# A change to a kernel

A Trainium2 kernel in Tile. Each change is traced through the code before it is run; then its result is given, and at the end why.

## The inputs

From the reference program:

~~~python
D_MODEL = 1024
BATCH = 1
SEQ = 256
DEPTH = 2
N_EVEN = (DEPTH + 1) // 2
N_ODD = DEPTH // 2
DN_ALPHA = (2.0 * DEPTH) ** 0.25
DN_BETA = (8.0 * DEPTH) ** -0.25
LN_EPS = 1e-5
NEG = -1e30
Q_BLOCK = 128
GM_WIDTH = D_MODEL // 2
GM_GROUPS = 4
GM_GROUP_DIM = GM_WIDTH // GM_GROUPS
GM_CHUNK = 128
MLA_HEADS = 8
MLA_NOPE = 64
MLA_ROPE = 32
MLA_V = 64
MLA_Q_RANK = D_MODEL // 4
MLA_KV_RANK = D_MODEL // 8
ROPE_BASE = 10000.0
AB_IN = 2 * GM_WIDTH + MLA_Q_RANK + MLA_KV_RANK + MLA_ROPE
AB_MIX = GM_WIDTH + MLA_HEADS * MLA_V
AB_SPLITS = (GM_WIDTH, 2 * GM_WIDTH, 2 * GM_WIDTH + MLA_Q_RANK,
             2 * GM_WIDTH + MLA_Q_RANK + MLA_KV_RANK)
NSA_HEADS = 16
NSA_GROUPS = 2
NSA_HPG = NSA_HEADS // NSA_GROUPS
NSA_DH = 64
NSA_CMP_LEN = 32
NSA_CMP_STRIDE = 16
NSA_CMP_HIDDEN = 256
NSA_SEL_LEN = 64
NSA_TOPK = 8
NSA_SEL_QBLOCK = 64
NSA_WINDOW = 512
NSA_BRANCHES = 3
NSA_KV = NSA_GROUPS * NSA_DH
C_MIX = NSA_HEADS * NSA_DH
NSA_FORCE = 1e4
MOE_GROUPS = 4
~~~

The reference program's inputs, by name, type and shape:

~~~text
x: float32 [1, 256, 1024]
positions: int32 [1, 256]
ab_w_in: float32 [1, 1024, 1440]
ab_gm_ln_g: float32 [1, 512]
ab_gm_ln_b: float32 [1, 512]
ab_gm_ws: float32 [1, 4, 128, 128]
ab_gm_bs: float32 [1, 4, 128]
ab_mla_q_norm: float32 [1, 256]
ab_mla_kv_norm: float32 [1, 128]
ab_mla_w_uq: float32 [1, 256, 768]
ab_mla_w_uk: float32 [1, 128, 512]
ab_mla_w_uv: float32 [1, 128, 512]
ab_w_o: float32 [1, 1024, 1024]
c_w_in: float32 [1, 1024, 1840]
c_cmp_pos: float32 [1, 2, 32, 64]
c_w_ck1: float32 [1, 2048, 256]
c_w_ck2: float32 [1, 256, 64]
c_w_cv1: float32 [1, 2048, 256]
c_w_cv2: float32 [1, 256, 64]
c_gate_b: float32 [1, 48]
c_w_o: float32 [1, 1024, 1024]
moe_w_rg: float32 [2, 1024, 4]
moe_b_rg: float32 [2, 4]
moe_w_re: float32 [2, 1024, 32]
moe_b_re: float32 [2, 32]
moe_w_gate: float32 [2, 32, 1024, 256]
moe_w_up: float32 [2, 32, 1024, 256]
moe_w_down: float32 [2, 32, 256, 1024]
ln1_g: float32 [2, 1024]
ln1_b: float32 [2, 1024]
ln2_g: float32 [2, 1024]
ln2_b: float32 [2, 1024]
~~~

## The kernel

This version passes the check below. Parts that the changes do not touch are left out, as marked.

~~~python
import math
from contextlib import ExitStack
from functools import partial
import numpy as np
import concourse.bass as bass
import concourse.tile as tile
from concourse import mybir
from concourse.masks import make_identity
F32 = mybir.dt.float32
F32R = mybir.dt.float32r
BF16 = mybir.dt.bfloat16
I32 = mybir.dt.int32
AF = mybir.ActivationFunctionType
ALU = mybir.AluOpType
AX = mybir.AxisListType.X
PSUM = bass.MemoryType.PSUM
SEQ, D = 256, 1024
ALPHA = float(4.0 ** 0.25)
EPS = 1e-5
NEG = -1e30
KC = D // 128
HEADS0, NOPE, ROPE = 8, 64, 32
SCALE0 = float((NOPE + ROPE) ** -0.5)
SCALE1 = 0.125
NBLK = 15
GELU_A = math.sqrt(0.044715)
GELU_B = math.sqrt(2.0 / math.pi)
NQ = 8
NR = 40
RING = 21
# ... lines 31 to 38 stand in the diff
         + [(f"WO{i}", 2048) for i in range(4)],
         [("KVC", 2048), ("NAT0", 1216), ("NAT1", 1472), ("KSW", 2048), ("CK0", 2048), ("CK1", 2048), ("CV0", 2048),
          ("CV1", 2048)] + [(f"Q{i}", 2048) for i in range(4)] + [(f"WO{i}", 2048) for i in range(4)])
ORDER = ("A0 P xTl P P A1 P V0 V1 U0 P U1 P xTh yTh P X P qT UQ UKV Z kT Y SG WO1 P yTl P P M M M WO3 P WO2 M  "
         "M M WO0 M M M P M M M P M P M P M M",
         "NAT1 P P NAT0 P KSW xTl xTh P P KVC P Q0 P P X Z P QA Y Q1 P P P CK0 CK1 CV1 CV0 Q2 P P QB Q3 M P M  "
         "M WO0 P M P M M WO2 M M P WO1 M WO3 M M P M M P M M M M M")
WARM = (4, 0)
W1 = (7, 0)
AUTO = (6, 7)
PV = (1,)
WP = ()
POOL = ((1, 3), (9, 10))
PLAN = dict(p=[-4.8, 1.9, 5.2, 7.3, 10.0, 15.9, 18.9, 24.2, 28.5, 36.3, 40.5, 46.0], spl=2.6, pq=0.65,
            nat=8.5, blk=[6.0, 15.5], cmp=[15.1, 17.1], key=10.2,
            net=[20.0, 20.4, 22.1, 22.5, 24.6, 25.1, 26.5], qe=2.4,
            cm=[[29.1, 30.3, 31.3, 32.3], [54.8, 55.7, 55.8, 58.4]],
            b=[22.2, 28.0, 35.7, 43.1, 50.6, 57.9, 63.5, 73.7], s=[-1.7, 0.0, 1.5], hi=1.1, ex=1.1, we=2.3,
# ... lines 57 to 71 stand in the diff
        for n in range(NBLK):
# ... lines 73 to 78 stand in the diff
    c[:, C_FRQ] = np.tile(freq, 8)
    for r in (0, 64):
        c[r:r + 32, C_FRQ + 1] = 0.25
        c[r:r + 32, C_FRQ + 2] = math.pi / 2
        c[r:r + 64, C_FRQ + 3] = 1.0
        c[r + 32:r + 48, C_FRQ + 3] = -1.0
    mask = np.where(p[:, None] >= p[None, :], 0.0, NEG)
    return c, np.concatenate([p[:, None] < p[None, :], mask], 1).astype(np.float32)
class Ring:
    def __init__(self, pool, nc, size):
        self.pool, self.nc = pool, nc
        self.items, self.tiles, self.at = [], {}, 0
        self.places = list(range(size))
    def add(self, key, src=None, cols=2048, dtype=F32):
        self.items.append((key, src, cols, dtype))
    def pump(self, upto=None):
        while self.at < len(self.items) and self.places and (upto is None or self.at < upto):
            key, src, cols, dtype = self.items[self.at]
            place = self.places.pop(0)
            t = self.pool.tile([128, 2048], dtype, name=f"ring{self.at}", tag=f"ring{place}", bufs=1)
# ... lines 99 to 104 left out
    def renew(self, key, dtype):
        place = self.tiles[key][1]
        self.renewed = getattr(self, "renewed", 0) + 1
        t = self.pool.tile([128, 2048], dtype, name=f"renewed{self.renewed}", tag=f"ring{place}", bufs=1)
        self.tiles[key] = (t, place)
    def free(self, *keys):
        self.places += [self.tiles[key][1] for key in keys]
        self.pump()
def trunk(ctx, tc, a, out):
    nc = tc.nc
    consts = ctx.enter_context(tc.tile_pool(name="consts", bufs=1))
    ringp = ctx.enter_context(tc.tile_pool(name="ring", bufs=1))
    work = ctx.enter_context(tc.tile_pool(name="work", bufs=1))
    psum = ctx.enter_context(tc.tile_pool(name="psum", bufs=1, space=PSUM))
    V, S, G, T = nc.vector, nc.scalar, nc.gpsimd, nc.tensor
    cnt = [0]
    def nm(p):
        cnt[0] += 1
        return f"{p}_{cnt[0]}"
    def w4(dt=F32):
        return work.tile([128, 1024], dt, name=nm("w4"), tag="w4", bufs=2)
    def p2(dt=F32):
        return work.tile([128, 512], dt, name=nm("p2"), tag="p2", bufs=BUFS[0])
# ... lines 128 to 131 left out
    def sm(n):
        size = 18 if n <= 18 else 64
        return work.tile([128, size], F32, name=nm("sm"), tag=f"s{size}", bufs={18: SM[0], 64: SM[1]}[size])[:, :n]
    def k1(dt=F32):
        return work.tile([128, 256], dt, name=nm("k1"), tag="k1", bufs=BUFS[1])
    def ps(tag):
        bufs = {"A": 2, "S": 2, "T": 2, "O": 1, "C": 1}[tag]
        return psum.tile([128, 512], F32, name=nm("ps" + tag), tag=tag, bufs=bufs)
    def mm(o, lhsT, rhs, start, stop):
        T.matmul(o, lhsT, rhs, start=start, stop=stop, skip_group_check=True)
    x = consts.tile([128, 2, D], F32, name="x")
    cst = consts.tile([128, C_END], F32, name="cst")
    tri = k1()
    posi = k1(I32)[:, 0:128]
# ... lines 146 to 150 left out
    ring = Ring(ringp, nc, RING)
    m0, m1, moe = a["m0"], a["m1"], a["moe"]
    pairs = [0, 0]
    def add(layer, names):
        slots = {n: (i, c) for i, (n, c) in enumerate(SLOTS[layer])}
        pre = 0
        for e in names.split():
# ... lines 158 to 165 left out
            elif e in slots:
                i, c = slots[e]
# ... lines 168 to 170 left out
        add_moe(layer, pre, 12 * len(QUADS[layer]))
        ring.add(("R", layer))
    def add_moe(l, lo, hi):
        for i in range(lo, hi):
            q = QUADS[l][i // 12]
            ring.add((l, q, i % 12), moe[l, q, i % 12])
    for l in range(2):
        add(l, ORDER[l])
    def load_router(l):
        wr[0] = work.tile([128, KC, NR], F32, name=f"wr{l}", tag="wr", bufs=1)
        nc.sync.dma_start(wr[0], a["wr"][l].rearrange("p (k n) -> p k n", k=KC))
    def first_loads():
# ... lines 183 to 189 left out
        dma(cst, a["cst"])
# ... lines 191 to 197 left out
    ident = consts.tile([128, 128], F32, name="ident")
# ... lines 199 to 207 left out
    def first_constants():
        make_identity(nc, ident)
        V.tensor_copy(idb, ident)
    def more_constants():
# ... lines 212 to 216 left out
        V.tensor_scalar(aident, ident, ALPHA, None, op0=ALU.mult)
        V.tensor_copy(maskb, tri[:, 128:256])
        V.tensor_copy(trib, tri[:, 0:128])
    def bcast_rows(o, row, n):
        for i in range(n):
            mm(o[:, i * 128:(i + 1) * 128], ident[:, row + i:row + i + 1].to_broadcast([128, 128]), vec, i == 0, True)
    def rsqrt(v, eps, scale=None):
        n = v.shape[-1]
        t, r = sm(n), sm(n)
        if scale is None:
            V.tensor_scalar(t, v, eps, None, op0=ALU.add)
        else:
            V.tensor_scalar(t, v, scale, eps, op0=ALU.mult, op1=ALU.add)
        G.tensor_tensor(r, t, mhalf[:, :n], op=ALU.pow)
        return r
    HALF = [slice(0, 512), slice(512, 1024)]
    turns = [0]
    def split(src, n, small=False, sub=None):
        if small:
            w = []
            turns[0] += 1
            for h in range(n // 512):
                w.append([quarter(small - 1, turns[0] % 2 * 2 + i) for i in range(2)] if h else (p2(F32R), p2(F32R)))
                evac_split(*w[h], src[:, HALF[h]])
# ... lines 241 to 244 left out
        S.activation(hi, src, AF.Copy)
        (sub or V).tensor_tensor(lo, src, hi.bitcast(F32), op=ALU.subtract)
        return key, (hi, lo)
    def evac_split(hi, lo, src):
        S.activation(hi, src, AF.Copy)
        V.tensor_tensor(lo, src, hi.bitcast(F32), op=ALU.subtract)
# ... lines 251 to 254 left out
    def transpose_x(h, l, t, f):
        p = ps("T")
        for i in range(4):
            k = 4 * f + i
            T.transpose(p[:, i * 128:(i + 1) * 128], x[:, t, k * 128:(k + 1) * 128], ident)
        sl = (slice(None), slice(4 * f, 4 * f + 4), slice(t * 128, (t + 1) * 128))
        p = p.rearrange("p (k n) -> p k n", k=4)
        S.activation(h[sl], p, AF.Copy)
        return lambda: V.tensor_tensor(l[sl], p, h[sl].bitcast(F32), op=ALU.subtract)
    def warm(n, tag="T"):
        if n == 0:
            return
        p = ps(tag)
# ... lines 268 to 272 left out
    class Fill:
# ... lines 274 to 283 left out
        def rest(self):
# ... lines 285 to 287 left out
    class Splits:
# ... lines 289 to 294 left out
        def ahead(self):
            if self.at < len(self.parts):
                key, c0, n, last = self.parts[self.at]
                self.ready.append(split(ring.get(key)[:, c0:c0 + n], n, self.layer + 1 if self.at in self.small else 0, G if self.at in self.pool else V))
                if last:
                    ring.free(key)
# ... lines 301 to 306 left out
        def done(self):
            key = self.out.pop(0)
            if key is not None:
                ring.free(key)
    def gelu2(o, src, n, shape=None):
        b, c = p2()[:, :n], p2()[:, :n]
        S.activation(b, src, AF.Square, scale=GELU_A)
        V.scalar_tensor_tensor(c, b, 1.0, src, op0=ALU.add, op1=ALU.mult)
        S.activation(b, c, AF.Tanh, scale=GELU_B)
# ... lines 316 to 319 left out
    def stats(src, st=None):
        if st is None:
            st = sm(12).rearrange("p (h s) -> p h s", h=2)
            for h in range(2):
                V.bn_stats(st[:, h], src[h])
        mv = sm(2)
        V.bn_aggr(mv, st)
        return mv[:, 0:1], rsqrt(mv[:, 1:2], EPS)
    def gain_bias(l):
        o = ring.get(("R", l))
        for i in range(4):
            p = ps("T")
            bcast_rows(p, 32 * l + 16 + 4 * i, 4)
            S.activation(o[:, 512 * i:512 * i + 512], p, AF.Copy)
        return o[:, 0:1024], o[:, 1024:2048]
    def router_prep(l):
        w = wr[0]
        g, b = [col[:, P_LN + 16 * l + 8 * j:P_LN + 16 * l + 8 * j + 8, None].to_broadcast([128, KC, NR]) for j in range(2)]
        t = p2()
        wb, sums = t[:, 0:KC * NR].rearrange("p (k n) -> p k n", k=KC), t[:, KC * NR:(KC + 2) * NR]
        G.tensor_tensor(wb, w, b, op=ALU.mult)
        G.tensor_tensor(w, w, g, op=ALU.mult)
        for i, v in enumerate((wb, w)):
            V.tensor_reduce(sums[:, i * NR:(i + 1) * NR], v.rearrange("p k n -> p n k"), axis=AX, op=ALU.add)
        p = ps("C")
        mm(p[:, 0:2 * NR], oneh.to_broadcast([128, 128]), sums, True, False)
        mm(p[:, 0:NR], ident[:, V_RB + l:V_RB + l + 1].to_broadcast([128, 128]), vec[:, 0:NR], False, True)
        r = work.tile([128, 2, NR], F32, name=nm("rb"), tag="rb", bufs=2)
# ... lines 348 to 354 left out
    def project(l):
        acc = [[ps("A"), ps("A")], [ps("S"), ps("S")]]
        ks = WO_ORDER[l]
        ws = Splits([((f"WO{k // 2}", l), k % 2 * 1024, 1024, k ^ 1 in ks[:j]) for j, k in enumerate(ks)], 1, SMALL, layer=l)
        ys = [y_parts(l, k) for k in range(KC)]
        held = []
        def products(t, i):
            k = ks[i]
            if i == 0:
                for h in range(2):
                    mm(acc[t][h], aident, x[:, t, HALF[h]], True, False)
            y = [part[:, t * 128:(t + 1) * 128] for part in ys[k]]
            for h in range(2):
                w = held[i][h] if i in SMALL else [part[:, HALF[h]] for part in held[i]]
                mm3(acc[t][h], y, w, False, i == KC - 1)
# ... lines 370 to 376 left out
        return acc, step, products
    def close_mixer(l, rb, acc, step, products):
        nn, nm_ = [], []
        def raw(t):
            for h in range(2):
                S.activation(x[:, t, HALF[h]], acc[t][h], AF.Copy)
            return x[:, t], *stats(acc[t])
        def affine(h, of):
            p = ps("T")
            bcast_rows(p, 32 * l + 8 * of + 4 * h, 4)
            for t in range(2):
                xs = x[:, t, HALF[h]]
                V.tensor_tensor(xs, xs, p, op=(ALU.mult, ALU.add)[of])
        affines = [partial(affine, h, of) for h in range(2) for of in range(2)]
        def normalise(t):
            n, mean, r = nn[t]
            nmr = sm(1)
            V.scalar_tensor_tensor(nmr, mean, -1.0, r, op0=ALU.mult, op1=ALU.mult)
            nm_.append(nmr)
            for h in range(2):
                S.activation(n[:, HALF[h]], n[:, HALF[h]], AF.Identity, bias=nmr, scale=r)
        def scaled(t, o):
            r, nmr = nn[t][2], nm_[t]
            lb, lg = sm(NR), sm(NR)
# ... lines 401 to 403 left out
        for j in range(AUTO[l], KC):
# ... lines 405 to 408 left out
        products(1, KC - LAG)
        o0 = logits(l, xt)
        for i in range(KC - LAG + 1, KC):
            products(1, i)
        ring.free(*[(k, l) for k in (("yTh", "yTl"), ("QA", "QB"))[l]], ("X", l))
        w32 = work.tile([128, 2, 32], F32, name=nm("w32"), tag="w32", bufs=1)
        lg0 = scaled(0, o0)
        nn.append(raw(1))
        acc2 = [[ps("A"), ps("A")], [ps("S"), ps("S")]]
        for h in range(2):
            mm(acc2[0][h], zerob, idb[:, None, :].to_broadcast([128, 4, 128]), True, False)
        warm(2)
        xt = transposed(nn[1][0], True)
        selb = work.tile([128, 2, 32], BF16, name=nm("selb"), tag="selb", bufs=1)
        weights0 = route(lg0, 0, selb, w32)
        normalise(1)
        o1 = logits(l, xt)
        for h in range(2):
# ... lines 427 to 433 stand in the diff
        warm(W1[1])
        c = P_LN + 16 * l
        xg = halves_of(w4())
        gain = col[:, c:c + 8], col[:, c + 8:c + 16]
        second = pick(dd, xg, gain)
        def rest():
# ... lines 440 to 446 stand in the diff
        for i, (t, h) in enumerate(steps):
            for t1, h1 in steps[begun:i + ahead]:
                V.scalar_tensor_tensor(x[:, t1, HALF[h1]], acc[t1][h1], mr[t1][0], g[:, HALF[h1]], op0=ALU.subtract, op1=ALU.mult)
            begun = max(begun, i + ahead)
            if i == 0:
                mean, r = mr[1]
                rest, nmr = x[:, 1, HALF[1]], sm(1)
                V.scalar_tensor_tensor(nmr, mean, -1.0, r, op0=ALU.mult, op1=ALU.mult)
                S.activation(rest, acc[1][1], AF.Identity, bias=nmr, scale=r)
                G.tensor_tensor(rest, rest, g[:, HALF[1]], op=ALU.mult)
                G.tensor_tensor(rest, rest, b[:, HALF[1]], op=ALU.add)
            V.scalar_tensor_tensor(x[:, t, HALF[h]], x[:, t, HALF[h]], mr[t][1], b[:, HALF[h]], op0=ALU.mult, op1=ALU.add)
            after(t, h)
        after(1, 1)
    def rotary():
        cs = k1()
        ang, rr, rk_, pf, pr = [t[:, i:i + 128] for t in (p2(), p2()) for i in (0, 128, 256)][:5]
        G.tensor_copy(pf, posi)
        G.tensor_scalar(ang, pf, cst[:, C_FRQ:C_FRQ + 1], None, op0=ALU.mult)
        G.tensor_scalar(rr, ang, 1.0 / (2 * math.pi), cst[:, C_FRQ + 1:C_FRQ + 2], op0=ALU.mult, op1=ALU.add)
        G.tensor_scalar(rk_, rr, 12582912.0, None, op0=ALU.add)
        G.tensor_scalar(rr, rk_, 12582912.0, None, op0=ALU.subtract)
        c1 = 6.28125
        c2 = float((np.array([2 * math.pi - c1], np.float32).view(np.uint32) & np.uint32(0xFFFFF000)).view(np.float32)[0])
        c3 = float(np.float32(2 * math.pi - c1 - c2))
# ... lines 472 to 474 left out
        G.tensor_scalar(rk_, ang, cst[:, C_FRQ + 2:C_FRQ + 3], 3.1415925, op0=ALU.add, op1=ALU.min)
        G.tensor_scalar(rr, rk_, -3.1415925, None, op0=ALU.max)
        G.memset(cs[:64], 1.0)
        def sine():
            for h in range(2):
                r = slice(64 * h, 64 * h + 64)
                S.activation(cs[64:128, 128 * h:128 * h + 128], rr[r], AF.Sin, scale=cst[r, C_FRQ + 3:C_FRQ + 4])
        return cs, sine
    def natural_rotary(cs):
        pt = ps("T")
        for t in range(2):
            T.transpose(pt[:, t * 128:(t + 1) * 128], cs[:, t * 128:(t + 1) * 128], ident)
        csn = k1()
        S.activation(csn, pt[:, :256], AF.Copy)
        return csn
    def mixer0():
        def halves(keys, width, depth=1):
            return Splits([(key, f * 2 * width, 2 * width, f == 1) for key in keys for f in range(2)], depth)
        def natural(ws, width, o):
            for i in range(4):
                w = ws.next()
                for t in range(2):
                    for kk in range(2):
                        k = 2 * i + kk
                        mm3(o[t][:, :width], (xh[:, k, t * 128:(t + 1) * 128], xl[:, k, t * 128:(t + 1) * 128]),
                            (w[0][:, kk * width:(kk + 1) * width], w[1][:, kk * width:(kk + 1) * width]), k == 0, k == KC - 1)
                    yield
                ws.done()
        pa = [ps("S"), ps("S")]
        with tc.manual_schedule():
            first_loads()
            xh = ring.get(("xTh", 0)).rearrange("p (k n) -> p k n", k=KC)
            xl = ring.get(("xTl", 0)).rearrange("p (k n) -> p k n", k=KC)
# ... lines 508 to 523 left out
        sc = w4()
        cqT = sc[:, 0:512].rearrange("p (k n) -> p k n", k=2)
        ckvT = sc[:, 512:768]
        g2 = w4().rearrange("p (t n) -> p t n", t=2)
# ... lines 528 to 536 left out
        for g in range(4):
            G.affine_select(ws[:, g], ws[:, g], pattern=[[1, 128]], compare_op=ALU.is_ge, fill=0.0, base=0,
                            channel_multiplier=-1)
        def gated():
            pv = [ps("A"), ps("A")]
# ... lines 542 to 547 left out
            pu = [ps("A"), ps("A")]
            for i in range(4):
                w = wu.next()
                for kk in range(2):
                    k = 2 * i + kk
                    for g in range(4):
# ... lines 554 to 558 left out
                        mm(o, wlo, xh[:, k], False, k == KC - 1)
                wu.done()
                if i < 2:
                    t = i
                    st, mv = sm(6), sm(2)
# ... lines 564 to 566 left out
                    V.scalar_tensor_tensor(g2[:, t], g2[:, t], mv[:, 0:1], sg[:, 0:512], op0=ALU.subtract, op1=ALU.mult)
                    V.scalar_tensor_tensor(g2[:, t], g2[:, t], r, sg[:, 512:1024], op0=ALU.mult, op1=ALU.add)
                yield
            ring.free(("xTh", 0), ("xTl", 0), "SG")
            for b in range(2):
                gelu2(ug[:, 2 * b:2 * b + 2].rearrange("p g n -> p (g n)"), pu[b], 512)
            for t in range(2):
                p = ps("C")
# ... lines 575 to 577 left out
                y = p2().rearrange("p (g n) -> p g n", g=4)
                n = slice(t * 128, (t + 1) * 128)
                V.scalar_tensor_tensor(y, p.rearrange("p (g n) -> p g n", g=4), 0.5, ug[:, :, n], op0=ALU.mult, op1=ALU.mult)
                evac_split(yh[:, 0:4, n], yl[:, 0:4, n], y)
# ... lines 582 to 584 left out
        for t in range(2):
            ss = sm(2)
            c = ug_[:, HALF[t]]
            S.activation(c[:, 0:256], pa[t][:, 0:256], AF.Square, scale=1.0 / 16.0, accum_out=ss[:, 0:1])
            S.activation(c[:, 256:384], pa[t][:, 256:384], AF.Square, scale=float(128 ** -0.5), accum_out=ss[:, 1:2])
# ... lines 590 to 593 left out
        for t in range(2):
            c, r = cl[t]
            G.memset(c[:, 384:448], 0.0)
            tmp = sm(64)
            ct, sn = csn[:, t * 128 + 64:t * 128 + 96], csn[:, t * 128 + 96:t * 128 + 128]
            V.tensor_tensor(tmp[:, 0:32], pa[t][:, 384:416], ct, op=ALU.mult)
# ... lines 600 to 607 left out
        for t in range(2):
            p = ps("T")
            for i in range(4):
                T.transpose(p[:, i * 128:(i + 1) * 128], cl[t][0][:, i * 128:(i + 1) * 128], ident)
            pt.append(p)
        rb = router_prep(0)
        for t in range(2):
            n = slice(t * 128, (t + 1) * 128)
            p = pt[t]
            for k in range(2):
                S.activation(cqT[:, k, n], p[:, k * 128:(k + 1) * 128], AF.Copy, scale=col[:, P_QN + k:P_QN + k + 1])
# ... lines 619 to 621 left out
        def qk_heads(hp):
            p = ps("S")
# ... lines 624 to 628 left out
            p = ps("C")
            mm(p[:, 0:256], ukv[:, hp * 128:(hp + 1) * 128], ckvT, True, True)
            for j in range(2):
                S.activation(kT[:64, 2 * hp + j], p[64 * j:64 * j + 64, 0:256], AF.Copy)
        def scores(hp):
            sx = [ps("S"), ps("S")]
# ... lines 635 to 641 left out
            pr, mx, nb, su, r = [quarter(0, hp % 2 * 2 + t) for t in range(2)], sm(4), sm(4), sm(4), sm(4)
            for t in range(2):
                w, e = 128 * (t + 1), slice(2 * t, 2 * t + 2)
                V.tensor_reduce(mx[:, e], sx[t][:, 0:2 * w].rearrange("p (h n) -> p h n", h=2), axis=AX, op=ALU.max)
                V.tensor_scalar(nb[:, e], mx[:, e], -SCALE0, None, op0=ALU.mult)
                for j in range(2):
                    S.activation(pr[t][:, j * w:(j + 1) * w], sx[t][:, j * w:(j + 1) * w], AF.Exp,
                                 bias=nb[:, 2 * t + j:2 * t + j + 1], scale=SCALE0, accum_out=su[:, 2 * t + j:2 * t + j + 1])
# ... lines 650 to 657 left out
            for j in range(2):
                p = ps("T")
                T.transpose(p[:, 0:128], pr[0][:, j * 128:(j + 1) * 128], ident)
                T.transpose(p[:, 128:256], pr[1][:, j * 256:j * 256 + 128], ident)
                T.transpose(p[:, 256:384], pr[1][:, j * 256 + 128:j * 256 + 256], ident)
                t = quarter(0, 6 + j)
                (S.activation(t[:, :384], p[:, :384], AF.Copy) if j == 0 else V.tensor_copy(t[:, :384], p[:, :384]))
                tt.append(t)
            yield
            o = ps("O")
# ... lines 668 to 675 left out
            p = ps("S")
# ... lines 677 to 700 left out
    def open_mixer1(acc, g, b, mr):
# ... lines 702 to 711 left out
        pn = [ps("C"), ps("O")]
# ... lines 713 to 722 left out
        late = []
# ... lines 724 to 746 left out
    def mixer1(xh, xl, pn):
# ... lines 748 to 754 left out
        out, part = {}, {}
# ... lines 756 to 845 left out
        def cleared():
            zz = sm(64)
# ... lines 848 to 850 left out
        def second():
            pk2 = tmp["pk2"] = ps("C")
# ... lines 853 to 857 left out
        def compressed_kv():
            pk2, kf, vcc = tmp["pk2"], sm(30), sm(64)
            V.tensor_scalar(kf[0:64], pk2[0:64, 0:30], 0.5, None, op0=ALU.mult)
            S.activation(vcc[0:120], pk2[0:120, 64:128], AF.Copy)
            kfv = kf[0:64].rearrange("p (g n) -> p g n", g=2)
            for r in range(2):
                rows = slice(r * 64, r * 64 + 64)
                V.tensor_copy(kcs[rows, 0, :, 0:15], kfv)
                V.tensor_tensor(kcs[rows, 1, :, 0:15], kfv, kcs[0:64, 0, :, 0:15].bitcast(F32), op=ALU.subtract)
            V.tensor_tensor(vb, vcc[0:120, None, :].to_broadcast([120, 8, 64]),
                            cst[0:120, C_BLK:C_BLK + 8, None].to_broadcast([120, 8, 64]), op=ALU.mult)
            ring.free(("NAT1", 1))
        cm, cts = {}, {}
        def cmp_scores(hb):
            pcm = ps("C").rearrange("p (t b n) -> p t b n", t=2, b=8, n=32)
# ... lines 873 to 877 left out
        def cmp_exp(hb):
            pcm = cm[hb]
            e = cm[hb] = p2()[:, 0:240].rearrange("p (t b n) -> p t b n", t=2, b=8)
            ef = e.rearrange("p t b n -> p (t b) n")
            mx = sm(16)
# ... lines 883 to 885 left out
            V.tensor_reduce(mx, ef, axis=AX, op=ALU.max)
            V.tensor_tensor(ef, ef, mx[:, :, None].to_broadcast([128, 16, 15]), op=ALU.subtract)
            S.activation(ef, ef, AF.Exp)
        def cmp_weigh(hb):
            e = cm[hb]
            ef = e.rearrange("p t b n -> p (t b) n")
            su, fac = sm(16), sm(16)
            V.tensor_reduce(su, ef, axis=AX, op=ALU.add)
# ... lines 894 to 901 left out
        def cmp_turn(hb):
            p = ps("C")
            for t in range(2):
                T.transpose(p[0:120, t * 128:(t + 1) * 128], cm[hb][:, t].rearrange("p b n -> p (b n)"), ident)
            ct = cts[hb] = k1()
            S.activation(ct[0:120], p[0:120, 0:256], AF.Copy)
        UNITS = ((0, 0, (0, 1)), (4, 1, (0,)), (6, 1, (1,)))
        sx, pr, fc, pt, oc = {}, {}, {}, {}, {}
        def scores(c, u):
            hb, ci = divmod(c, 4)
            _, t, gs = UNITS[u]
            if u == 0:
                fc[c] = sm(8), sm(8), sm(8), sm(8)
            sx[c, u] = ps("S")
            w, n = 128 * (t + 1), 2 * len(gs)
            sv = sx[c, u].rearrange("p (g b n) -> p g b n", g=len(gs), b=2)
            for i, g in enumerate(gs):
# ... lines 919 to 922 left out
        def highest(c, u):
            i0, t, gs = UNITS[u]
            n = 2 * len(gs)
            V.tensor_reduce(fc[c][0][:, i0:i0 + n], sx[c, u].rearrange("p (a n) -> p a n", a=n), axis=AX, op=ALU.max, negate=True)
        def exps(c, u):
            i0, t, gs = UNITS[u]
# ... lines 929 to 932 left out
            for i in range(2 * len(gs)):
                S.activation(p[:, i * w:(i + 1) * w], sx[c, u][:, i * w:(i + 1) * w], AF.Exp, bias=nb[:, i0 + i:i0 + i + 1],
                             accum_out=su[:, i0 + i:i0 + i + 1])
        def weigh(c, u):
            i0, t, gs = UNITS[u]
            n, w = 2 * len(gs), 128 * (t + 1)
# ... lines 939 to 942 left out
            V.tensor_tensor(fac[:, e].rearrange("p (g b) -> p g b", b=2), rs[:, e].rearrange("p (g b) -> p g b", b=2),
                            gv[:, t, 1:3, gs[0]:gs[-1] + 1, c].rearrange("p b g -> p g b"), op=ALU.mult)
# ... lines 945 to 950 left out
        def turn(c, j):
            g, b = divmod(j, 2)
            p = pt[c, j] = ps("T")
            T.transpose(p[:, 0:128], pr[c, 0][:, (2 * g + b) * 128:(2 * g + b + 1) * 128], ident)
            T.transpose(p[:, 128:256], pr[c, 1 + g][:, b * 256:b * 256 + 128], ident)
            T.transpose(p[:, 256:384], pr[c, 1 + g][:, b * 256 + 128:b * 256 + 256], ident)
        def turned(c, j):
            p = pt[c, j]
            t = pt[c, j] = quarter(1, 6 + j) if j < 2 else spare[:, 512 * j - 1024:512 * j - 512]
            (V.tensor_copy if j in PV else lambda o, i: S.activation(o, i, AF.Copy))(t[:, :384], p[:, :384])
        def apply(c, j):
            g, b = divmod(j, 2)
            if j == 0:
                oc[c] = ps("O")
# ... lines 965 to 972 left out
        def mixed(c):
            evac_split(*y_parts(1, c), oc[c][:, 0:256])
# ... lines 975 to 988 left out
        for f, t in zip((hidden, gathered, gelu_1, gelu_2, gelu_3, second, compressed_kv), Z["net"]):
# ... lines 990 to 993 left out
        for c in range(8):
            at(Z["p"][4 + c] + Z["qe"], queries, c)
            b = Z["b"][c]
            for u in range(3):
# ... lines 998 to 1000 left out
                at(t + Z["ex"], exps, c, u)
# ... lines 1002 to 1012 left out
        ring.free(("Y", 1), ("Z", 1))
        ring.renew(("X", 1), F32R)
    iota0, iota1 = cst[:, C_IOTA:C_IOTA + 32], cst[:, C_IOTA + 1:C_IOTA + 33]
    def bc(v, *shape):
        return v.to_broadcast([128, *shape])
    def transposed(n, act=False):
        xt = w4().rearrange("p (k n) -> p k n", k=KC)
        for f in range(2):
            p = ps("T")
            for i in range(4):
                k = 4 * f + i
                T.transpose(p[:, i * 128:(i + 1) * 128], n[:, k * 128:(k + 1) * 128], ident)
            dst = xt[:, 4 * f:4 * f + 4].rearrange("p k n -> p (k n)")
            (S.activation(dst, p, AF.Copy) if act or f == 0 else V.tensor_copy(dst, p))
        return xt
    def logits(l, xt):
        o = ps("C")[:, 0:NR]
        for k in range(KC):
            mm(o, xt[:, k], wr[0][:, k], k == 0, k == KC - 1)
        return o
    def route(o, t, selb, w32):
        buf = work.tile([128, 192], F32, name=nm("rt"), tag="rt", bufs=2)
        at = [0]
# ... lines 1036 to 1038 left out
        ix = work.tile([128, 16], mybir.dt.uint32, name=nm("ix"), tag="ix", bufs=2)
# ... lines 1040 to 1043 left out
        V.tensor_tensor(ne, iota0[:, 0:4], bc(ix[:, 0:1], 4), op=ALU.not_equal)
        V.scalar_tensor_tensor(em.rearrange("p (g e) -> p g e", g=4), bc(ne[:, :, None], 4, 8), NEG,
# ... lines 1046 to 1049 left out
        V.tensor_tensor(oh, bc(iota0[:, None, :], 2, 32), bc(ix[:, 8:10, None], 2, 32), op=ALU.is_equal)
        V.tensor_tensor(selb[:, t], oh[:, 0], oh[:, 1], op=ALU.add)
        def weights():
            at[0] = 117
            ng, ge, gs, d, p12, w = b(1), b(4), b(1), b(1), b(2), b(32)
            V.tensor_scalar(ng, gm[:, 0:1], -1.0, None, op0=ALU.mult)
            S.activation(ge, o[:, 0:4], AF.Exp, bias=ng, accum_out=gs)
            V.tensor_tensor(d, em8[:, 1:2], em8[:, 0:1], op=ALU.subtract)
            S.activation(d, d, AF.Exp)
            den = b(1)
            V.scalar_tensor_tensor(den, d, 1.0, gs, op0=ALU.add, op1=ALU.mult)
            V.reciprocal(den, den)
            V.tensor_scalar(p12[:, 0:1], den, 0.5, None, op0=ALU.mult)
            V.scalar_tensor_tensor(p12[:, 1:2], den, 0.5, d, op0=ALU.mult, op1=ALU.mult)
# ... lines 1064 to 1072 stand in the diff
        mm(p[:, 0:32], trib, selb[:, 0], False, False)
        mm(p[:, 32:64], trib, selb[:, 1], False, True)
# ... lines 1075 to 1105 stand in the diff
    def places(q, rt, base, new=None):
        dd = (new or p2)()
        rk = rt[0][:, :, 4 * q:4 * q + 4, None]
        if isinstance(base, float):
            at = C_IOTA + 1 - int(base)
            V.tensor_tensor(dd[:, 0:256].rearrange("p (t e s) -> p t e s", t=2, e=4), rk.to_broadcast([128, 2, 4, 32]),
                            cst[:, None, None, at:at + 32].to_broadcast([128, 2, 4, 32]), op=ALU.is_equal)
            return dd
        for t in range(2):
            V.scalar_tensor_tensor(dd[:, t * 128:(t + 1) * 128].rearrange("p (e s) -> p e s", e=4),
                                   rk[:, t].to_broadcast([128, 4, 32]), base,
                                   iota1[:, None, :].to_broadcast([128, 4, 32]), op0=ALU.add, op1=ALU.is_equal)
        return dd
    def pick(d, xg, gain=None):
        def half(f):
            p = [ps("T")] * 2 if gain is None else [ps("T"), ps("T")]
            for i in range(4):
                k = 4 * f + i
                for t in range(2):
                    mm(p[i // 2][:, i * 128:(i + 1) * 128], x[:, t, k * 128:(k + 1) * 128], d[:, t * 128:(t + 1) * 128], t == 0, t == 1)
            dst = xg[f]
            if gain is None:
                (S.activation(dst, p[0], AF.Copy) if f == 0 else V.tensor_copy(dst, p[0]))
                return
            for i in range(4):
                k = 4 * f + i
                n = slice(i * 128, (i + 1) * 128)
                if i // 2:
                    V.tensor_scalar(dst[:, n], p[1][:, n], gain[0][:, k:k + 1], gain[1][:, k:k + 1], op0=ALU.mult, op1=ALU.add)
                else:
# ... lines 1136 to 1142 stand in the diff
        p = ps(tr)
        for t in range(2):
# ... lines 1145 to 1163 stand in the diff
                late[0].pop(0)()
                if k == KC - 1:
                    late[0].pop(0)()
            slot = ring.get((l, q, k))
            for (xg, _, _), p in zip(gs, hp):
# ... lines 1169 to 1176 stand in the diff
            gs = [late[1]()]
        hs = []
        for (_, _, wsl), p in zip(gs, hp):
            e = p2()
            e, h = e[:, 0:256], e[:, 256:512]
            S.activation(e, p[:, 0:256], AF.Tanh, scale=0.5)
            V.scalar_tensor_tensor(e, e, 1.0, p[:, 0:256], op0=ALU.add, op1=ALU.mult)
            V.scalar_tensor_tensor(h, e, wsl, p[:, 256:512], op0=ALU.mult, op1=ALU.mult)
            hs.append((e, h))
        res = nxt() if nxt is not None else None
        hts = []
        for ht, h in hs:
            p = ps(tr)
            for f in range(2):
                T.transpose(p[:, f * 128:(f + 1) * 128], h[:, f * 128:(f + 1) * 128], ident)
            S.activation(ht, p[:, 0:256], AF.Copy)
            hts.append(ht)
        halves_ = [(0, 512, (8, 9)), (512, 1024, (10, 11))]
        if q == QUADS[l][-1]:
            halves_[1:] = [(512, 768, (10,)), (768, 1024, (11,))]
        st = [sm(18).rearrange("p (h s) -> p h s", h=3) for _ in range(2)] if last else None
        mr = []
        for i, (c0, c1, slots) in enumerate(halves_):
            yp, n = [ps("T")[:, :c1 - c0] for _ in gs], c1 - c0
            for f in range(2):
                slot = ring.get((l, q, slots[f % len(slots)]))
                for p, ht in zip(yp, hts):
# ... lines 1204 to 1210 stand in the diff
                    y = p2(F32R)
                    y = y[:, 0:256], y[:, 256:512]
                    evac_split(*y, p[:, c - c0:c - c0 + 256])
                    for part in y:
                        for t in range(2):
                            mm(acc[t][c // 512][:, c % 512:c % 512 + 256], dt[:, t * 128:(t + 1) * 128], part, False, False)
            if last:
                for t in range(2):
                    V.bn_stats(st[t][:, i], acc[t][c0 // 512][:, c0 % 512:c0 % 512 + n])
        if last:
            return [stats(None, s) for s in st]
# ... lines 1222 to 1231 stand in the diff
                    for h in range(2):
                        mm(acc[t][h], aident, x[:, t, HALF[h]], False, False)
            if i == 1 and l == 0:
# ... lines 1235 to 1241 stand in the diff
    for l in range(2):
        p = project(l)
        for j in range(AUTO[l]):
            p[1](j)
        with tc.manual_schedule():
            m = close_mixer(l, *m, *p)
        acc, gb, gs, rb1 = moe_layer(l, *m)
# ... lines 1249 to 1255 stand in the diff
                ln2(acc, *gb, mr, lambda t, h: nc.sync.dma_start(o[:, t, HALF[h]], x[:, t, HALF[h]]), 2)
                return
            m = open_mixer1(acc, *gb, mr)
        mixer1(*m)
        m = (rb1,)
def pack(i):
    z = lambda *s: np.zeros(s, np.float32)
    f = lambda k: np.asarray(i[k])
    def rows(w):
        return w.reshape(-1, 128, w.shape[-1]).transpose(1, 0, 2)
    m0 = z(12, 128, 2048)
    w = f("ab_w_in")[0]
    u, v, a = rows(w[:, 0:512]), rows(w[:, 512:1024]), rows(w[:, 1024:1440])
# ... lines 1269 to 1273 left out
    m0[4] = np.concatenate([uq, uq[..., 80:96], uq[..., 64:80]], -1).reshape(128, -1)
# ... lines 1275 to 1282 left out
    m1[0] = np.stack([kc, vc], 1).reshape(128, -1)
    nat = np.concatenate([vs, vw, rows(w[:, 1792:1840])], -1)
# ... lines 1285 to 1287 left out
    m1[3] = np.stack([ks, kw], 1).reshape(128, -1)
# ... lines 1289 to 1294 left out
    moe = np.empty((2, NQ, 12, 128, 2048), np.float32)
    gu = moe[:, :, 0:8].reshape(2, NQ, 8, 128, 4, 2, 256)
    for j, k in enumerate(("moe_w_gate", "moe_w_up")):
        gu[..., j, :] = f(k).reshape(2, NQ, 4, 8, 128, 256).transpose(0, 1, 3, 4, 2, 5)
    moe[:, :, 0:8] = gu.reshape(2, NQ, 8, 128, 2048)
    dn = f("moe_w_down").reshape(2, NQ, 4, 2, 128, 2, 512).transpose(0, 1, 5, 3, 4, 2, 6)
    moe[:, :, 8:12] = dn.reshape(2, NQ, 4, 128, 2048)
    for l in range(2):
        q = QUADS[l][-1]
        dn = f("moe_w_down")[l, 4 * q:4 * q + 4, :, 512:].reshape(4, 2, 128, 2, 256)
        moe[l, q, 10:12] = dn.transpose(3, 2, 0, 1, 4).reshape(2, 128, 2048)
# ... lines 1306 to 1317 left out
    col[:, P_QN:P_QN + 2] = f("ab_mla_q_norm")[0].reshape(2, 128).T
    col[:, P_KVN] = f("ab_mla_kv_norm")[0]
    col[:, P_POS:P_POS + 32] = f("c_cmp_pos")[0].reshape(2, 16, 2, 64).transpose(2, 3, 0, 1).reshape(128, 32)
    for l in range(2):
        for j, k in enumerate(("ln1_g", "ln1_b")):
            c = P_LN + 16 * l + 8 * j
            col[:, c:c + 8] = f(k)[l].reshape(8, 128).T
    cst, tri = constants()
# ... lines 1326 to 1328 left out
    return {"x": f("x"), "pos": f("positions"), "m0": m0, "m1": m1, "moe": moe, "vec": vec, "col": col,
            "wr": np.ascontiguousarray(wr).reshape(2, 128, KC * NR), "cst": cst, "tri": tri}
def kernel(**inputs):
    import concourse.bacc as _bacc
    from concourse.bass_utils import run_bass_kernel_spmd as _run
    arrays = {f"in_{k}": np.ascontiguousarray(v) for k, v in pack(inputs).items()}
# ... lines 1335 to 1337 left out
    out = nc.dram_tensor("out", (1, SEQ, D), F32, kind="ExternalOutput").ap()
# ... lines 1339 to 1342 left out
~~~

## The check

Each version is built for the chip and then run in the instruction-level simulator with its race detector on. The run must end, and the outputs must be finite and agree with the reference within bounds. A version can fail by a data race, a semaphore race, a deadlock, NaN or inf, wrong values, a read of memory that it has not written, or a refusal by the build. The simulator fills memory that was never written with NaN and refuses most reads of bytes that still belong to an earlier tile. Tile gives a tile its slot at its first write; tiles of one tag take their slots in the order in which the code first writes them, while other ready work may be reordered; a deadlock over slots is found when the kernel is built.

## Change 1, to the kernel above

~~~diff
--- before.py
+++ after.py
@@ -31,8 +31,9 @@
 BUFS = (4, 4)
 SM = (14, 5)
 STATIC_CHUNKS = ([1, 1, 1, 1, 1, 1, 1, 1], [1, 1, 1, 1, 1, 1, 2, 2])
-QUADS = ([0, 1, 2, 3, 4, 5, 6, 7], [0, 4, 6, 7, 1, 2, 5, 3])
+QUADS = ([0, 1, 2, 3, 4, 5, 6, 7], [0, 4, 1, 6, 2, 7, 5, 3])
 LAG = 2
+OVERFLOW_AT = 6
 W3 = (7, 6)
 SMALL = (0, 2, 4, 6)
 SLOTS = ([("A0", 1664), ("A1", 1664), ("V0", 2048), ("V1", 2048), ("UQ", 2048), ("UKV", 1536), ("U0", 2048), ("U1", 2048)]
@@ -57,15 +58,15 @@
             t=[5.0, 5.3, 6.6, 8.4], cp=0.4, av=1.0, ca=10.1, ev=10.8,
             dt=[0, 2.9, 0, 5.7, 0.0, -0.7, 0.1, 0.9])
 WO_ORDER = ([4, 5, 6, 0, 1, 2, 3, 7], [0, 1, 2, 3, 4, 5, 6, 7])
-C_IOTA, C_THR, C_SEL, C_CMP, C_BLK, C_FRQ, C_END = np.cumsum(
-    [0, 65, 7, 30, 32, 8, 4]).tolist()
+C_IOTA, C_THR, C_SEL, C_CMP, C_BLK, C_FRQ, C_CAP, C_END = np.cumsum(
+    [0, 65, 7, 30, 32, 8, 4, 16]).tolist()
 V_GMG, V_GMB, V_GMS, V_RB, V_GATE = 64, 68, 72, 76, 78
 P_QN, P_KVN, P_POS, P_LN, P_END = 0, 2, 3, 35, 67
 def constants():
     c = np.zeros((128, C_END), np.float32)
     p = np.arange(128)
     c[:, C_IOTA:C_IOTA + 65] = np.arange(65)
-    c[:, C_THR:C_THR + 7] = 32.0 * np.arange(1, 8)
+    c[:, C_THR:C_THR + 7] = 32.0 * np.arange(7)
     for m in range(30):
         c[:, C_SEL + m] = (p % 32) == m
     for t in range(2):
@@ -73,6 +74,8 @@
             c[:, C_CMP + t * 16 + n] = (t * 128 + p) >= 16 * n + 31
     for b in range(8):
         c[:, C_BLK + b] = 0.5 * ((p // NBLK) == b)
+    for l in range(2):
+        c[:, C_CAP + 8 * l:C_CAP + 8 * l + 8] = 32.0 * np.array(STATIC_CHUNKS[l])
     half = ROPE // 2
     freq = np.exp(np.float32(-math.log(10000.0)) * np.arange(half, dtype=np.float32)
                   / np.float32(half)).astype(np.float32)
@@ -427,7 +430,7 @@
             mm(acc2[1][h], zerob, idb[:, None, :].to_broadcast([128, 4, 128]), True, False)
         warm(W1[0])
         weights1 = route(scaled(1, o1), 1, selb, w32)
-        rk, ct, counts = rank(selb)
+        rk, ct, counts = rank(l, selb)
         rt = rk, w32, ct
         dd = places(0, rt, 0.0, k1)
         counts()
@@ -440,7 +443,7 @@
             weights0()
             weights1()
             return (xg, *back(0, rt, dd, "O"))
-        return rt, acc2, (xg, [second] + affines, rest, (weights0, weights1), gain)
+        return rt, acc2, (xg, [second] + affines, rest)
     def ln2(acc, g, b, mr, after, ahead=1):
         steps = [(0, 0), (0, 1), (1, 0)]
         begun = 0
@@ -1064,9 +1067,9 @@
             V.tensor_scalar(w, oh[:, 0], p12[:, 0:1], None, op0=ALU.mult)
             V.scalar_tensor_tensor(w32[:, t], oh[:, 1], p12[:, 1:2], w, op0=ALU.mult, op1=ALU.add)
         return weights
-    def rank(selb):
+    def rank(l, selb):
         rk = work.tile([128, 2, 32], F32, name=nm("rk"), tag="rk", bufs=1)
-        ct = work.tile([128, 8], I32, name=nm("ct"), tag="ct", bufs=1)
+        ct = work.tile([128, 9], I32, name=nm("ct"), tag="ct", bufs=1)
         p = ps("T")
         mm(p[:, 32:64], oneb, selb[:, 0], True, False)
         mm(p[:, 64:96], oneb, selb[:, 0], False, False)
@@ -1075,31 +1078,65 @@
         mm(p[:, 64:96], oneb, selb[:, 1], False, True)
         V.scalar_tensor_tensor(rk, p[:, 0:64].rearrange("p (t e) -> p t e", t=2), 1.0, selb, op0=ALU.add, op1=ALU.mult)
         def counts():
-            with nc.allow_low_precision("counts"):
-                V.tensor_reduce(ct, p[:, 64:96].rearrange("p (q e) -> p q e", q=8), axis=AX, op=ALU.max)
+            most, over = sm(16), work.tile([128, 8, 7], F32, name=nm("over"), tag="s64", bufs=SM[1])
+            V.tensor_reduce(most[:, 0:8], p[:, 64:96].rearrange("p (q e) -> p q e", q=8), axis=AX, op=ALU.max)
+            V.tensor_tensor(most[:, 8:16], most[:, 0:8], cst[:, C_CAP + 8 * l:C_CAP + 8 * l + 8], op=ALU.subtract)
+            V.tensor_tensor(over, bc(most[:, 8:16, None], 8, 7), bc(cst[:, None, C_THR:C_THR + 7], 8, 7), op=ALU.is_gt)
+            with nc.allow_low_precision("chunks"):
+                V.tensor_reduce(ct[:, 0:8], over, axis=AX, op=ALU.add)
+                V.tensor_reduce(ct[:, 8:9], over.rearrange("p q c -> p (q c)"), axis=AX, op=ALU.add)
         return rk, ct, counts
-    def overflow(l, q, rt, acc, before=(), gain=None):
-        n0 = STATIC_CHUNKS[l][q]
-        ct = rt[2]
-        count = nc.values_load(ct[0:1, q:q + 1], min_val=0, max_val=SEQ,
-                               skip_runtime_bounds_check_because="the tokens of one expert")
-        with tc.If(count > 32 * n0):
-            for f in before:
-                f()
+    def overflow(l, rt, acc):
+        def value(i, most):
+            return nc.values_load(rt[2][0:1, i:i + 1], min_val=0, max_val=most,
+                                  skip_runtime_bounds_check_because="a sum of zeros and ones")
+        with tc.If(value(8, 56) > 0):
             base = work.tile([128, 1], F32, name=nm("base"), tag="base", bufs=1)
-            V.memset(base, -32.0 * n0)
-            cf, ex = sm(1), sm(7)
-            nx = work.tile([128, 1], I32, name=nm("nx"), tag="nx", bufs=1)
-            V.tensor_copy(cf, ct[:, q:q + 1])
-            V.tensor_tensor(ex, bc(cf, 7), cst[:, C_THR:C_THR + 7], op=ALU.is_gt)
-            with nc.allow_low_precision("chunks"):
-                V.tensor_reduce(nx, ex, axis=AX, op=ALU.add)
-            n = nc.values_load(nx[0:1, 0:1], min_val=0, max_val=7,
-                               skip_runtime_bounds_check_because="a sum of seven zeros and ones")
-            with tc.For_i(n0, n + 1):
-                g = gather(q, rt, base, "O", gain)
-                experts(l, q, [g], acc, False, False, "O")
-                V.tensor_scalar(base, base, -32.0, None, op0=ALU.add)
+            for q in range(NQ):
+                V.memset(base, -32.0 * STATIC_CHUNKS[l][q])
+                with tc.For_i(0, value(q, 7)), tc.manual_schedule():
+                    more(l, q, gather(q, rt, base, "O"), acc)
+                    V.tensor_scalar(base, base, -32.0, None, op0=ALU.add)
+    def more(l, q, g, acc):
+        xg, dt, wsl = g
+        def piece(k, j):
+            w = p2()
+            nc.gpsimd.dma_start(w, moe[l, q, k][:, j * 512:(j + 1) * 512])
+            return w
+        p = ps("C")
+        for k in range(KC):
+            for j in range(4):
+                mm(p[32 * j:32 * j + 32], xg[k // 4][:, k % 4 * 128 + 32 * j:k % 4 * 128 + 32 * j + 32], piece(k, j),
+                   k == 0, k == KC - 1)
+        e = p2()
+        e, h = e[:, 0:256], e[:, 256:512]
+        S.activation(e, p[:, 0:256], AF.Tanh, scale=0.5)
+        V.scalar_tensor_tensor(e, e, 1.0, p[:, 0:256], op0=ALU.add, op1=ALU.mult)
+        V.scalar_tensor_tensor(h, e, wsl, p[:, 256:512], op0=ALU.mult, op1=ALU.mult)
+        p = ps("T")
+        for f in range(2):
+            T.transpose(p[:, f * 128:(f + 1) * 128], h[:, f * 128:(f + 1) * 128], ident)
+        ht = p2()[:, 0:256]
+        S.activation(ht, p[:, 0:256], AF.Copy)
+        for c0 in (0, 512):
+            yp = ps("T")
+            for f in range(2):
+                for j in range(4):
+                    hf = ht[:, f * 128 + 32 * j:f * 128 + 32 * j + 32]
+                    o = yp[32 * j:32 * j + 32]
+                    if c0 and q == QUADS[l][-1]:
+                        for i in range(2):
+                            mm(o[:, i * 256:(i + 1) * 256], hf, piece(10 + i, j)[:, f * 256:(f + 1) * 256],
+                               f == 0 and i == 0, f == 1)
+                    else:
+                        mm(o, hf, piece((8, 10)[c0 // 512] + f, j), f == 0, f == 1)
+            for c in range(c0, c0 + 512, 256):
+                y = p2(F32R)
+                y = y[:, 0:256], y[:, 256:512]
+                evac_split(*y, yp[:, c - c0:c - c0 + 256])
+                for part in y:
+                    for t in range(2):
+                        mm(acc[t][c // 512][:, c % 512:c % 512 + 256], dt[:, t * 128:(t + 1) * 128], part, False, False)
     def gathers(l, rt, q):
         n = STATIC_CHUNKS[l][q]
         return [gather(q, rt, -32.0 * c, "O" if n == 1 else "T") for c in range(n)]
@@ -1136,7 +1173,7 @@
                     S.activation(dst[:, n], p[0][:, n], AF.Identity, scale=gain[0][:, k:k + 1], bias=gain[1][:, k:k + 1])
         half(0)
         return lambda: half(1)
-    def back(q, rt, dd, tr):
+    def back(q, rt, dd, tr, often=True):
         d, dw = dd[:, 0:256], (p2() if dd.shape[1] == 256 else dd[:, 256:512])[:, 0:256]
         V.tensor_tensor(dw.rearrange("p (t e s) -> p t e s", t=2, e=4), d.rearrange("p (t e s) -> p t e s", t=2, e=4),
                         rt[1][:, :, 4 * q:4 * q + 4, None].to_broadcast([128, 2, 4, 32]), op=ALU.mult)
@@ -1145,19 +1182,20 @@
             T.transpose(p[:, t * 128:(t + 1) * 128], d[:, t * 128:(t + 1) * 128], ident)
         for t in range(2):
             mm(p[:, 256:257], dw[:, t * 128:(t + 1) * 128], oneh, t == 0, t == 1)
-        dt = k1(F32R)
+        dt = k1(F32R) if often else p2(F32R)[:, 0:256]
         S.activation(dt, p[:, 0:256], AF.Copy)
-        wsl = work.tile([128, 1], F32, name=nm("wsl"), tag="wsl", bufs=4)
+        wsl = work.tile([128, 1], F32, name=nm("wsl"), tag="wsl" if often else "wslo", bufs=4 if often else 1)
         V.tensor_copy(wsl, p[:, 256:257])
         return dt, wsl
     def halves_of(t):
         return t[:, HALF[0]], t[:, HALF[1]]
-    def gather(q, rt, base, tr, gain=None):
+    def gather(q, rt, base, tr):
         dd = places(q, rt, base)
-        xg = halves_of(w4()) if isinstance(base, float) else (p2(), p2())
-        pick(dd, xg, gain)()
-        return xg, *back(q, rt, dd, tr)
-    def experts(l, q, gs, acc, last, stream, tr, nxt=None, late=None):
+        often = isinstance(base, float)
+        xg = halves_of(w4()) if often else (p2(), p2())
+        pick(dd, xg)()
+        return xg, *back(q, rt, dd, tr, often)
+    def experts(l, q, gs, acc, last, tr, nxt=None, late=None):
         hp = [ps("CO"[i]) for i in range(len(gs))]
         for k in range(KC):
             if late and k >= KC // 2:
@@ -1169,8 +1207,7 @@
                 for j in range(4):
                     mm(p[32 * j:32 * j + 32], xg[k // 4][:, k % 4 * 128 + 32 * j:k % 4 * 128 + 32 * j + 32],
                        slot[:, j * 512:(j + 1) * 512], k == 0, k == KC - 1)
-            if stream:
-                ring.free((l, q, k))
+            ring.free((l, q, k))
             if last:
                 warm(WARM[0], "O")
         if late:
@@ -1204,7 +1241,7 @@
                     for j in range(4):
                         c = j * 512 + (f * n if n < 512 else 0)
                         mm(p[32 * j:32 * j + 32], ht[:, f * 128 + 32 * j:f * 128 + 32 * j + 32], slot[:, c:c + n], f == 0, f == 1)
-                if stream and (f or len(slots) == 2):
+                if f or len(slots) == 2:
                     ring.free((l, q, slots[f % len(slots)]))
             for p, (_, dt, _) in zip(yp, gs):
                 for c in range(c0, c1, 256):
@@ -1222,10 +1259,11 @@
         return res
     def moe_layer(l, rt, acc, begun):
         rb = None
-        gs, late = [(begun[0], None, None)], begun[1:3]
+        gs, late = [(begun[0], None, None)], begun[1:]
         for i, q in enumerate(QUADS[l][:-1]):
-            overflow(l, q, rt, acc, *(() if i else begun[3:]))
-            gs = experts(l, q, gs, acc, False, True, "O" if STATIC_CHUNKS[l][q] == 1 else "T",
+            if i == OVERFLOW_AT:
+                overflow(l, rt, acc)
+            gs = experts(l, q, gs, acc, False, "O" if STATIC_CHUNKS[l][q] == 1 else "T",
                          lambda: gathers(l, rt, QUADS[l][i + 1]), None if i else late)
             if i == 0:
                 for t in range(2):
@@ -1235,7 +1273,6 @@
                 load_router(1)
             if i == 2 and l == 0:
                 rb = router_prep(1)
-        overflow(l, QUADS[l][-1], rt, acc)
         return acc, gain_bias(l), gs, rb
     o = out.rearrange("b (t p) d -> p (b t) d", p=128)
     m = mixer0()
@@ -1249,7 +1286,7 @@
         tc.no_sync_barrier()
         with tc.manual_schedule():
             q = QUADS[l][-1]
-            mr = experts(l, q, gs, acc, True, True, "O" if STATIC_CHUNKS[l][q] == 1 else "T")
+            mr = experts(l, q, gs, acc, True, "O" if STATIC_CHUNKS[l][q] == 1 else "T")
         tc.no_sync_barrier()
         with tc.manual_schedule():
             if l == 1:
~~~

### Trace

1. Hunks in order.
   - Constants: `QUADS[1]` becomes `[0, 4, 1, 6, 2, 7, 5, 3]`; `OVERFLOW_AT = 6` is new.
   - `C_CAP` adds 16 columns to `cst`, and `C_THR` now holds 0, 32, ..., 192.
   - `constants()` fills `C_CAP`.
   - `close_mixer`: `rank(l, selb)`; the returned tuple drops `(weights0, weights1)` and `gain`.
   - `rank`: `ct` is [128, 9] I32; `counts` uses `most` (tag s18) and `over` (tag s64).
   - `overflow` is one If per layer with eight For_i loops; `more` is new, using p2 tiles, PSUM tags C and T, and `acc`.
   - `back` and `gather`: `often` selects k1/wsl or p2/wslo.
   - `experts` loses `stream`; `moe_layer` calls `overflow` once, at i = 6; both call sites change.

2. Constant columns. The cumsum of [0,65,7,30,32,8,4,16] is 0, 65, 72, 102, 134, 142, 146, 162: eight values for eight names. `C_CAP` is 146, and 8*1+8 more reaches 162 = `C_END`. `STATIC_CHUNKS` is defined above `constants`. Growth of `cst` is 64 bytes per partition; `ct` grows by 4, and `nx` leaves as `wslo` arrives. The total cannot be formed and the growth is small.

3. Count arithmetic. Is the number of extra chunks right? For 1 static chunk, a maximum of 33 gives `most` = 1, above threshold 0 only, so 1. A maximum of 64 gives 32: above 0, not above 32, so 1. A maximum of 256 gives 224, above all seven, so 7. Column 8 sums all 56, matching `value(8, 56)`. Both I32 reductions sit under `allow_low_precision`; the first reduction writes F32. Shapes: `most[:, 8:16, None]` is [128,8,1] and `cst[:, None, ...]` is [128,1,7], both broadcast to [128,8,7]. Only one PSUM input occurs, in the first reduction, which is legal on VectorE. This closes.

4. Slots in `counts`. Could `over` wait for ever on tag s64 with 5 slots? In `close_mixer`, `lb, lg = sm(NR), sm(NR)` gives two per `scaled`, so at most four from the two calls, and the logits stay live because `weights0` and `weights1` read them in `rest()`. `over` is the fifth and fits even with all four live. For s18, the live mean/variance, rsqrt and `nmr` tiles of two t are about six of 14; `most` fits.

5. The unpacked tuple. `late = begun[1:]` is `([second] + affines, rest)`. `late[0].pop(0)()` runs at k = 4..7 plus once more at k = 7: five calls for `second` and four affines. `late[1]()` is `rest`. So `x` is affine after i = 0, and a gather at i = 6 without `gain` reads the final `x`. `weights0`, `weights1` run in `rest`, so `w32` is written before `back` reads it.

6. Merged blocks. Six Ifs that cut the schedule are gone. Can this bring a slot cycle? Tiles of one tag are first written in code order, so no later tile takes a slot ahead of an earlier one; it suffices that program order fits. With the new order, i = 2 (q=1, one chunk) gathers q=6 (two): two w4 tiles after the gate/up products have finished with the old one; k1 holds 1+2 `dt`. At i = 3 there are 2+1. i = 4 and 5 repeat the pattern. All are within 4. hp uses C and O; the next gather's "O" comes after `hs` has read hp. `ring` items come from the same `QUADS`, and the last quad stays 3. This closes.

7. `overflow` slots, p2 with 4 buffers. First trip: `places` takes dd (1), xg takes 2, `back` puts dw in `dd[:,256:512]` since `dd.shape[1]` is 512, and `dt` takes the fourth. The fifth tile is the first `piece`; is a slot free? dd's last reader is the `mm(p[:, 256:257], dw...)`, earlier in program order, so yes. Pieces for k = 0..3 rotate in that slot; xg[0] leaves after k = 3, xg[1] after k = 7. Then e takes a slot, ht another, with dt: at most three, one spare. In the down part dt, ht, and a piece or y remain. The documentation describes a free pool of slots, so the long-lived `dt` does not block the rotation. No other p2 is live across the If: e, dd and y of i = 5 all have their readers before it, and the gathered q lives in w4, k1 and wsl.

8. PSUM in the loop. Banks: A2, S2, T2, O1, C1 are 8. `pick` uses T, `back` O, `more` C then T. C and O of the preceding `experts` were read before the If. Gate/up: `p[32j:32j+32]` with start at k = 0 clears bank × quadrant j, per the Trainium skill on PSUM; four j are four quadrants with K = 128, so no two row tiles. Closed.

9. The split down columns for q = 3. For j, f = 0: i = 0 starts and clears the whole 2 KiB bank of quadrant j; i = 1 has start False. Does it add to stale data? Its bits were just cleared, so it overwrites, as the skill's PSUM page states. At f = 1 both halves accumulate. Layout: `dn.transpose(3, 2, 0, 1, 4)` puts half first, then p, expert, f, 256, so `piece(10 + i, j)[:, f*256:...]` is expert j, hidden chunk f, half i. Normal quads: slot `8 + 2*half + f`, columns `j*512`. Both match.

10. Operands. `piece` is F32 from F32 DRAM issued on GpSimd with no cast, into SBUF. `xg`, `ht` are F32; `dt` and `part` are F32R as in `experts`. `acc` takes start False onto banks opened by `zerob`, to which the `aident` products at i = 0 are added. Each `ht` column block of 32 has its own expert's weights. `moe` is bound in `trunk`, and `more` is nested there.

11. Loops. `For_i(0, value(q, 7))` may have zero trips, where the old loop was entered only after a test. Whether a zero-trip loop is skipped at its head is not printed; a normal range loop does so, and the suspicion finds no contrary line. `base` is set to -32·n0 before each loop and lowered by 32 at the end of each body: first trip ranks 33..64 for n0 = 1, second 65..96. `iota1` is 1..32 against 1-based `rk`; right. `manual_schedule` inside a For_i inside an If is new; the printed text does not restrict it.

12. Call signatures: both `experts` calls drop the stream argument, `gather` is called with four arguments by `gathers` and `overflow`, `back` in `rest` keeps the default. No stale `C_THR` reader is printed besides `counts`.

13. Weighing. No fault follows from the printed lines. The riskiest new access is the `piece` stream sharing tag p2 with `dt` and `xg`; it is closed by `dw` living in dd and dd dying at the end of `back`. Residual risk is the builder's treatment of a manual schedule inside a loop. The forecast is a pass.

Verdict before the run: it passes the check (chance of passing: 75 in 100).

### Result

The version passed the check. It also gave the right result on a Trainium2 chip.

## Why change 1 passed

A near version deadlocked:

~~~text
DeadlockException: Deadlock detected!
Tile w4_268_2140 (needed by I-2091, BassTileConditionalBlock from kernel.py::1093) is waiting for a slot of tag 'w4' of pool 'work' (bufs=2); only 1 of that tag's slots is held (by w4_250_1995), but this control-flow block can't start until as many are free as its body uses.
Tile ring131_4259 (needed by I-4260, InstDMACopy from kernel.py::103) is waiting for a slot of tag 'ring1' of pool 'ring' (bufs=1); all of that tag's slots are held by ring110_1819.
Tile ring132_4265 (needed by I-4266, InstDMACopy from kernel.py::103) is waiting for a slot of tag 'ring20' of pool 'ring' (bufs=1); all of that tag's slots are held by ring111_1825.
[cut]
~~~

From that version to this one (the hunks that bear on the fault; 3 others are left out):

~~~diff
--- before.py
+++ after.py
@@ -1119,5 +1109,6 @@
                 mm(p[32 * j:32 * j + 32], xg[k // 4][:, k % 4 * 128 + 32 * j:k % 4 * 128 + 32 * j + 32], piece(k, j),
                    k == 0, k == KC - 1)
-        e, h, ht = k1(), k1(), k1()
+        e = p2()
+        e, h = e[:, 0:256], e[:, 256:512]
         S.activation(e, p[:, 0:256], AF.Tanh, scale=0.5)
         V.scalar_tensor_tensor(e, e, 1.0, p[:, 0:256], op0=ALU.add, op1=ALU.mult)
@@ -1126,4 +1117,5 @@
         for f in range(2):
             T.transpose(p[:, f * 128:(f + 1) * 128], h[:, f * 128:(f + 1) * 128], ident)
+        ht = p2()[:, 0:256]
         S.activation(ht, p[:, 0:256], AF.Copy)
         for c0 in (0, 512):
@@ -1140,5 +1132,6 @@
                         mm(o, hf, piece((8, 10)[c0 // 512] + f, j), f == 0, f == 1)
             for c in range(c0, c0 + 512, 256):
-                y = k1(F32R), k1(F32R)
+                y = p2(F32R)
+                y = y[:, 0:256], y[:, 256:512]
                 evac_split(*y, yp[:, c - c0:c - c0 + 256])
                 for part in y:
@@ -1181,5 +1174,5 @@
         half(0)
         return lambda: half(1)
-    def back(q, rt, dd, tr):
+    def back(q, rt, dd, tr, often=True):
         d, dw = dd[:, 0:256], (p2() if dd.shape[1] == 256 else dd[:, 256:512])[:, 0:256]
         V.tensor_tensor(dw.rearrange("p (t e s) -> p t e s", t=2, e=4), d.rearrange("p (t e s) -> p t e s", t=2, e=4),
@@ -1190,7 +1183,7 @@
         for t in range(2):
             mm(p[:, 256:257], dw[:, t * 128:(t + 1) * 128], oneh, t == 0, t == 1)
-        dt = k1(F32R)
+        dt = k1(F32R) if often else p2(F32R)[:, 0:256]
         S.activation(dt, p[:, 0:256], AF.Copy)
-        wsl = work.tile([128, 1], F32, name=nm("wsl"), tag="wsl", bufs=4)
+        wsl = work.tile([128, 1], F32, name=nm("wsl"), tag="wsl" if often else "wslo", bufs=4 if often else 1)
         V.tensor_copy(wsl, p[:, 256:257])
         return dt, wsl
@@ -1199,7 +1192,8 @@
     def gather(q, rt, base, tr):
         dd = places(q, rt, base)
-        xg = halves_of(w4())
+        often = isinstance(base, float)
+        xg = halves_of(w4()) if often else (p2(), p2())
         pick(dd, xg)()
-        return xg, *back(q, rt, dd, tr)
+        return xg, *back(q, rt, dd, tr, often)
     def experts(l, q, gs, acc, last, tr, nxt=None, late=None):
         hp = [ps("CO"[i]) for i in range(len(gs))]
~~~

The place most likely to break is the single overflow block at `OVERFLOW_AT`. It is entered while the next quad, already gathered, holds a w4 half-pair, a k1 `dt` and a `wsl`. Those are read only by the `experts` call after the block.

In the near version `gather` took `xg = halves_of(w4())` inside the block too. Its message gives the rule: the block "can't start until as many are free as its body uses". Here w4 has `bufs=2` and one slot is held, by w4_250_1995, likely the prefetched tile. Eight gathers in the body likely make it need both slots, so block and holder wait on each other. The ring waits likely follow from that.

The passing version keeps `halves_of(w4()) if often else (p2(), p2())`. The unchanged kernel had the same split, through `isinstance(base, float)`.

The block also leaves k1 and the "wsl" tag: `p2(F32R)[:, 0:256]`, "wslo", and p2 for `e`, `h`, `ht` and `y`. The near body drew many k1 tiles with one `dt` likely held, so k1 would likely have stalled next (not run). All readers of the earlier p2 tiles come before the block, so p2 can be wholly free when it starts.

The trace in hindsight. The forecast was right. Step 7 decided it, with "No other p2 is live across the If" and the prefetched quad in "w4, k1 and wsl"; it did not know that a block claims its slots before it starts.

Step 6 is false twice. "it suffices that program order fits": the near version needed one w4 at a time with one of two slots held, and still deadlocked. "Six Ifs that cut the schedule are gone": each layer had seven in the loop plus a final one, eight, and now has one, so seven are gone.

Step 13 credits `dw` in dd; the w4 split mattered more.

Step 11 guessed at zero-trip loops and at a manual schedule inside a loop. The build accepts the latter; whether a zero-trip loop ran is not shown.

To carry over. When pool tiles are used inside a Tile conditional block, check for each tag that the slots its whole body takes for tiles first written in it can all be free on entry, counting tiles prefetched before the block and read only after it.
